# Startup of the even layer: order of the x and weight loads, chunk-split first projection on the tensor engine, and order of the vector engine's input forms and rotary work

A Trainium2 kernel in raw Bass, reviewed for correctness before it was run.

## The reference

~~~python
import jax, jax.numpy as jnp
from jax import lax
import numpy as np
D_MODEL = 1024
BATCH = 1
SEQ = 512
DEPTH = 2
RET_HEADS = 4
RET_DV = D_MODEL // (2 * RET_HEADS)
RET_DK = RET_DV // 2
RET_CHUNK = 128
ROPE_BASE = 10000.0
LRU_WIDTH = D_MODEL // 2
LRU_BLOCKS = 4
LRU_BW = LRU_WIDTH // LRU_BLOCKS
LRU_CONV = 4
LRU_C = 8.0
HG_HEADS = 8
HG_DK = D_MODEL // HG_HEADS
HG_DV = D_MODEL // HG_HEADS
HG_CHUNK = 32
N_EXPERTS = 16
N_GROUPS = 4
EXPERTS_PER_GROUP = N_EXPERTS // N_GROUPS
TOP_K = 2
D_EXPERT = 512
MOE_BLOCK = 128
DN_ALPHA = (2.0 * DEPTH) ** 0.25
DN_BETA = (8.0 * DEPTH) ** -0.25
N_EVEN = (DEPTH + 1) // 2
N_ODD = DEPTH // 2
LN_EPS = 1e-5
RMS_EPS = 1e-6
EVEN_SPLITS = (RET_HEADS * RET_DK,
               2 * RET_HEADS * RET_DK,
               2 * RET_HEADS * RET_DK + RET_HEADS * RET_DV,
               2 * RET_HEADS * RET_DK + 2 * RET_HEADS * RET_DV,
               2 * RET_HEADS * RET_DK + 2 * RET_HEADS * RET_DV + LRU_WIDTH)
EVEN_IN = 2 * RET_HEADS * RET_DK + 2 * RET_HEADS * RET_DV + 2 * LRU_WIDTH
EVEN_OUT = RET_HEADS * RET_DV + LRU_WIDTH
ODD_IN = 5 * D_MODEL
kernel_name = 'hybrid_retention_rglru_hgrn2_grouped_moe_encoder'
def _layer_norm(x, w, b):
    xf = x.astype(jnp.float32)
    mu = jnp.mean(xf, axis=-1, keepdims=True)
    var = jnp.mean(jnp.square(xf - mu), axis=-1, keepdims=True)
    return ((xf - mu) * lax.rsqrt(var + LN_EPS) * w + b).astype(x.dtype)
def _head_norm(x):
    mu = jnp.mean(x, axis=-1, keepdims=True)
    var = jnp.mean(jnp.square(x - mu), axis=-1, keepdims=True)
    return (x - mu) * lax.rsqrt(var + LN_EPS)
def _rms_norm(x, w):
    return x * lax.rsqrt(jnp.mean(jnp.square(x), axis=-1, keepdims=True) + RMS_EPS) * w.astype(jnp.float32)
def _rotary(x, pos):
    d = x.shape[-1]
    inv_freq = ROPE_BASE ** (-jnp.arange(0, d, 2, dtype=jnp.float32) / d)
    ang = pos.astype(jnp.float32)[:, None] * inv_freq[None, :]
    cos = jnp.cos(ang)[None, :, None, :]
    sin = jnp.sin(ang)[None, :, None, :]
    x1, x2 = x[..., 0::2], x[..., 1::2]
    return jnp.stack([x1 * cos - x2 * sin, x1 * sin + x2 * cos], axis=-1).reshape(x.shape)
def _retention_bidir(q, k, v):
    B, S, H, dk = q.shape
    dv = v.shape[-1]
    C = RET_CHUNK
    N = S // C
    log_gamma = jnp.log1p(-(2.0 ** (-5.0 - jnp.arange(H, dtype=jnp.float32))))
    qc = (q * dk ** -0.5).reshape(B, N, C, H, dk)
    kc = k.reshape(B, N, C, H, dk)
    vc = v.reshape(B, N, C, H, dv)
    idx = jnp.arange(C, dtype=jnp.float32)
    d_intra = jnp.exp(log_gamma[:, None, None] * jnp.abs(idx[:, None] - idx[None, :]))
    scores = jnp.einsum('bnihd,bnjhd->bnhij', qc, kc) * d_intra
    o = jnp.einsum('bnhij,bnjhe->bnihe', scores, vc)
    q_dec_f = jnp.exp(log_gamma[None, :] * (idx[:, None] + 1.0))
    k_dec_f = jnp.exp(log_gamma[None, :] * (C - 1.0 - idx[:, None]))
    q_dec_b = jnp.exp(log_gamma[None, :] * (C - idx[:, None]))
    k_dec_b = jnp.exp(log_gamma[None, :] * idx[:, None])
    chunk_dec = jnp.exp(log_gamma * C)[None, :, None, None]
    kv_f = jnp.einsum('bnjhd,jh,bnjhe->nbhde', kc, k_dec_f, vc)
    kv_b = jnp.einsum('bnjhd,jh,bnjhe->nbhde', kc, k_dec_b, vc)
    def step(state, kv):
        return state * chunk_dec + kv, state
    init = jnp.zeros((B, H, dk, dv), jnp.float32)
    _, st_f = lax.scan(step, init, kv_f)
    _, st_b = lax.scan(step, init, kv_b, reverse=True)
    o = (o + jnp.einsum('bnihd,ih,nbhde->bnihe', qc, q_dec_f, st_f)
           + jnp.einsum('bnihd,ih,nbhde->bnihe', qc, q_dec_b, st_b))
    return o.reshape(B, S, H, dv)
def _rglru_bidir(x, conv_w, conv_b, gate_w, gate_b, lam):
    B, S, W = x.shape
    lo = LRU_CONV // 2
    hi = LRU_CONV - 1 - lo
    xc = lax.conv_general_dilated(x, conv_w.astype(jnp.float32)[:, None, :], window_strides=(1,),
                                  padding=[(lo, hi)], dimension_numbers=('NWC', 'WIO', 'NWC'),
                                  feature_group_count=W) + conv_b.astype(jnp.float32)
    xb = xc.reshape(B, S, LRU_BLOCKS, LRU_BW)
    gates = jax.nn.sigmoid(jnp.einsum('bsnc,zgncd->zgbsnd', xb, gate_w.astype(jnp.float32))
                           + gate_b.astype(jnp.float32)[:, :, None, None])
    gates = gates.reshape(2, 2, B, S, W)
    r, i = gates[:, 0], gates[:, 1]
    log_a = -LRU_C * r * jax.nn.softplus(-lam.astype(jnp.float32))[:, None, None, :]
    a = jnp.exp(log_a)
    b = jnp.sqrt(-jnp.expm1(2.0 * log_a)) * (i * xc[None])
    def comb(left, right):
        a1, b1 = left
        a2, b2 = right
        return a1 * a2, a2 * b1 + b2
    _, h_f = lax.associative_scan(comb, (a[0], b[0]), axis=1)
    _, h_b = lax.associative_scan(comb, (a[1], b[1]), axis=1, reverse=True)
    return h_f + h_b
def _gla_chunks(q, k, v, log_f):
    B, S, H, dk = q.shape
    dv = v.shape[-1]
    C = HG_CHUNK
    N = S // C
    def to_chunks(t):
        return t.reshape(B, N, C, H, t.shape[-1]).transpose(1, 0, 3, 2, 4)
    causal = jnp.tril(jnp.ones((C, C), dtype=bool))[:, :, None]
    def step(state, inp):
        qc, kc, vc, gc = inp
        b = jnp.cumsum(gc, axis=2)
        diff = b[:, :, :, None, :] - b[:, :, None, :, :]
        decay = jnp.exp(jnp.where(causal, diff, -jnp.inf))
        attn = jnp.einsum('bhid,bhjd,bhijd->bhij', qc, kc, decay)
        o = (jnp.einsum('bhij,bhje->bhie', attn, vc)
             + jnp.einsum('bhid,bhde->bhie', qc * jnp.exp(b), state))
        b_last = b[:, :, -1]
        new_state = (state * jnp.exp(b_last)[..., None]
                     + jnp.einsum('bhjd,bhje->bhde', kc * jnp.exp(b_last[:, :, None, :] - b), vc))
        return new_state, o
    init = jnp.zeros((B, H, dk, dv), jnp.float32)
    _, o = lax.scan(step, init, (to_chunks(q), to_chunks(k), to_chunks(v), to_chunks(log_f)))
    return o.transpose(1, 0, 3, 2, 4).reshape(B, S, H, dv)
def _even_mixer(h, w_in, w_out, conv_w, conv_b, gate_w, gate_b, lam):
    B, S, _ = h.shape
    proj = (h @ w_in).astype(jnp.float32)
    q, k, v, g, xr, gr = jnp.split(proj, list(EVEN_SPLITS), axis=-1)
    pos = jnp.arange(S)
    q = _rotary(q.reshape(B, S, RET_HEADS, RET_DK), pos)
    k = _rotary(k.reshape(B, S, RET_HEADS, RET_DK), pos)
    v = v.reshape(B, S, RET_HEADS, RET_DV)
    ret = _head_norm(_retention_bidir(q, k, v)).reshape(B, S, RET_HEADS * RET_DV)
    ret_out = jax.nn.silu(g) * ret
    lru_out = _rglru_bidir(xr, conv_w, conv_b, gate_w, gate_b, lam) * jax.nn.gelu(gr)
    return jnp.concatenate([ret_out, lru_out], axis=-1).astype(h.dtype) @ w_out
def _odd_mixer(h, w_in, w_out, lower_bounds, norm_w, layer):
    B, S, _ = h.shape
    proj = (h @ w_in).astype(jnp.float32)
    q, v, z_f, z_b, g = jnp.split(proj, 5, axis=-1)
    lb_all = jnp.cumsum(jax.nn.softmax(lower_bounds.astype(jnp.float32), axis=0), axis=0)
    lb = lb_all[layer] - lb_all[0]
    def heads(t):
        return t.reshape(B, S, HG_HEADS, -1)
    def forget(z):
        log_f = jnp.logaddexp(jnp.log(lb), jnp.log1p(-lb) + jax.nn.log_sigmoid(z))
        key = (1.0 - lb) * jax.nn.sigmoid(-z)
        return heads(log_f), heads(key)
    qh = heads(jax.nn.silu(q)) * HG_DK ** -0.5
    vh = heads(v)
    lf_f, k_f = forget(z_f)
    lf_b, k_b = forget(z_b)
    o_f = _gla_chunks(qh, k_f, vh, lf_f)
    flip = lambda t: jnp.flip(t, axis=1)
    o_b = flip(_gla_chunks(flip(qh), flip(k_b), flip(vh), flip(lf_b)))
    o = _rms_norm((o_f + o_b).reshape(B, S, HG_HEADS * HG_DV), norm_w) * jax.nn.silu(g)
    return o.astype(h.dtype) @ w_out
def _moe(h, router_w, w_gate, w_up, w_down):
    B, S, D = h.shape
    T = B * S
    x = h.reshape(T, D)
    probs = jax.nn.softmax((x @ router_w).astype(jnp.float32), axis=-1)
    top_v, top_i = lax.top_k(probs.reshape(T, N_GROUPS, EXPERTS_PER_GROUP), TOP_K)
    g_sel = jnp.argmax(jnp.sum(top_v, axis=-1), axis=-1)
    tok = jnp.arange(T, dtype=jnp.int32)
    vals = top_v[tok, g_sel]
    eidx = top_i[tok, g_sel] + g_sel[:, None].astype(jnp.int32) * EXPERTS_PER_GROUP
    gates = vals / jnp.sum(vals, axis=-1, keepdims=True)
    A = T * TOP_K
    flat_e = eidx.reshape(A).astype(jnp.int32)
    flat_tok = jnp.repeat(tok, TOP_K)
    flat_g = gates.reshape(A)
    order = jnp.argsort(flat_e)
    se = flat_e[order]
    counts = jnp.bincount(flat_e, length=N_EXPERTS).astype(jnp.int32)
    padded = (counts + MOE_BLOCK - 1) // MOE_BLOCK * MOE_BLOCK
    start = jnp.cumsum(counts) - counts
    ends_p = jnp.cumsum(padded)
    pstart = ends_p - padded
    dest = pstart[se] + jnp.arange(A, dtype=jnp.int32) - start[se]
    P = (A + MOE_BLOCK - 1) // MOE_BLOCK * MOE_BLOCK + N_EXPERTS * MOE_BLOCK
    nb = P // MOE_BLOCK
    buf_tok = jnp.zeros((P,), jnp.int32).at[dest].set(flat_tok[order])
    buf_gate = jnp.zeros((P,), jnp.float32).at[dest].set(flat_g[order])
    block_start = jnp.arange(nb, dtype=jnp.int32) * MOE_BLOCK
    block_e = jnp.minimum(jnp.searchsorted(ends_p, block_start, side='right'), N_EXPERTS - 1)
    xb = x[buf_tok].reshape(nb, MOE_BLOCK, D)
    def expert_block(args):
        xblk, e = args
        hid = jax.nn.silu(xblk @ w_gate[e]) * (xblk @ w_up[e])
        return hid @ w_down[e]
    yb = lax.map(expert_block, (xb, block_e)).reshape(P, D)
    y = jnp.zeros((T, D), h.dtype).at[buf_tok].add(yb * buf_gate[:, None].astype(yb.dtype))
    return y.reshape(B, S, D)
def setup_inputs(seed: int = 0) -> dict:
    key = jax.random.key(seed)
    ks = jax.random.split(key, 18)
    f32 = jnp.float32
    def nrm(k, shape, scale):
        return jax.random.normal(k, shape, f32) * scale
    x = nrm(ks[0], (BATCH, SEQ, D_MODEL), 1.0)
    w_in_even = nrm(ks[1], (N_EVEN, D_MODEL, EVEN_IN), D_MODEL ** -0.5)
    w_out_even = nrm(ks[2], (N_EVEN, EVEN_OUT, D_MODEL), EVEN_OUT ** -0.5 * DN_BETA)
    lru_conv_w = nrm(ks[3], (N_EVEN, LRU_CONV, LRU_WIDTH), LRU_CONV ** -0.5)
    lru_conv_b = nrm(ks[4], (N_EVEN, LRU_WIDTH), 0.01)
    lru_gate_w = nrm(ks[5], (N_EVEN, 2, 2, LRU_BLOCKS, LRU_BW, LRU_BW), LRU_BW ** -0.5)
    lru_gate_b = nrm(ks[6], (N_EVEN, 2, 2, LRU_BLOCKS, LRU_BW), 0.01)
    u = jax.random.uniform(ks[7], (N_EVEN, 2, LRU_WIDTH), f32, 0.9, 0.999)
    a = u ** (1.0 / LRU_C)
    lru_lambda = jnp.log(a) - jnp.log1p(-a)
    w_in_odd = nrm(ks[8], (N_ODD, D_MODEL, ODD_IN), D_MODEL ** -0.5)
    w_out_odd = nrm(ks[9], (N_ODD, HG_HEADS * HG_DV, D_MODEL), (HG_HEADS * HG_DV) ** -0.5 * DN_BETA)
    hg_lower_bounds = nrm(ks[10], (DEPTH, HG_HEADS * HG_DK), 0.5)
    hg_norm_w = 1.0 + nrm(ks[11], (N_ODD, HG_HEADS * HG_DV), 0.02)
    ln_w = 1.0 + nrm(ks[12], (DEPTH, 2, D_MODEL), 0.02)
    ln_b = nrm(ks[13], (DEPTH, 2, D_MODEL), 0.02)
    router_w = nrm(ks[14], (D_MODEL, N_EXPERTS), D_MODEL ** -0.5)
    moe_w_gate = nrm(ks[15], (DEPTH, N_EXPERTS, D_MODEL, D_EXPERT), D_MODEL ** -0.5)
    moe_w_up = nrm(ks[16], (DEPTH, N_EXPERTS, D_MODEL, D_EXPERT), D_MODEL ** -0.5)
    moe_w_down = nrm(ks[17], (DEPTH, N_EXPERTS, D_EXPERT, D_MODEL), D_EXPERT ** -0.5 * DN_BETA)
    return {'x': x, 'w_in_even': w_in_even, 'w_out_even': w_out_even,
            'lru_conv_w': lru_conv_w, 'lru_conv_b': lru_conv_b,
            'lru_gate_w': lru_gate_w, 'lru_gate_b': lru_gate_b, 'lru_lambda': lru_lambda,
            'w_in_odd': w_in_odd, 'w_out_odd': w_out_odd,
            'hg_lower_bounds': hg_lower_bounds, 'hg_norm_w': hg_norm_w,
            'ln_w': ln_w, 'ln_b': ln_b, 'router_w': router_w,
            'moe_w_gate': moe_w_gate, 'moe_w_up': moe_w_up, 'moe_w_down': moe_w_down}
def reference(x, w_in_even, w_out_even, lru_conv_w, lru_conv_b, lru_gate_w, lru_gate_b,
              lru_lambda, w_in_odd, w_out_odd, hg_lower_bounds, hg_norm_w, ln_w, ln_b,
              router_w, moe_w_gate, moe_w_up, moe_w_down):
    h = x
    for layer in range(DEPTH):
        j = layer // 2
        if layer % 2 == 0:
            y = _even_mixer(h, w_in_even[j], w_out_even[j], lru_conv_w[j], lru_conv_b[j],
                            lru_gate_w[j], lru_gate_b[j], lru_lambda[j])
        else:
            y = _odd_mixer(h, w_in_odd[j], w_out_odd[j], hg_lower_bounds, hg_norm_w[j], layer)
        h = _layer_norm(DN_ALPHA * h + y, ln_w[layer, 0], ln_b[layer, 0])
        y = _moe(h, router_w, moe_w_gate[layer], moe_w_up[layer], moe_w_down[layer])
        h = _layer_norm(DN_ALPHA * h + y, ln_w[layer, 1], ln_b[layer, 1])
    return h
_drawn_inputs = setup_inputs
def setup_inputs(seed=0):
    import zlib
    import numpy as np
    out = dict(_drawn_inputs(seed))
    spreads = {}
    factors = {'lru_gate_b': 8.0, 'hg_norm_w': 5.338}
    for name, (base, spread) in spreads.items():
        noise = np.random.default_rng([zlib.crc32(name.encode()), seed]).standard_normal(out[name].shape)
        drawn = base * np.exp(spread * noise) if base else spread * noise
        out[name] = __import__('jax').numpy.asarray(drawn.astype(out[name].dtype))
    for name, factor in factors.items():
        out[name] = (out[name] * factor).astype(out[name].dtype)
    return out
~~~

## The kernel before

This version passed the check below.

Parts that the change does not touch are left out, as marked.

~~~python
from contextlib import ExitStack
import numpy as np
import concourse.bass as bass
from concourse import mybir
F32 = mybir.dt.float32
I32 = mybir.dt.int32
U32 = mybir.dt.uint32
ALU = mybir.AluOpType
ACT = mybir.ActivationFunctionType
AX = mybir.AxisListType
P = 128
D = 1024
T = 512
NT = T // P
ND = D // P
DEPTH = 2
HR, DKR = 4, 64
LRU_BLOCKS = 4
CONV = 4
HG = 8
NE, NG, EPG = 16, 4, 4
FE = 512
NF = FE // P
PADC = T + CONV
STRIP = 32
STRIPS = [2, 2] + [3, 3, 2] * 4 + [2, 2]
FIRST_STRIP = [sum(STRIPS[:p]) for p in range(NE)]
NU = sum(STRIPS) * STRIP // P
CAP, SMALL = 3 * STRIP, 2 * STRIP
BY_RANK = [2] + [p for p in range(3, NE) if STRIPS[p] == 3] + [p for p in range(3, NE) if STRIPS[p] == 2] + [0, 1]
WIDE = STRIPS.count(3)
MAXX = 12
LAST = NU - 1
ROUNDS = 3
GATE, UP, DOWN = range(3)
BUFFERS = 9
PER_ROUND = MAXX // ROUNDS
ALPHA = float((2.0 * DEPTH) ** 0.25)
LN_EPS, RMS_EPS = 1e-5, 1e-6
GELU_C = 2.0 * float(np.sqrt(2.0 / np.pi))
BIG = 65536.0
LEVELS = 7
R_CW, R_CB, R_GB, R_LAM, R_LB, R_NW, R_LNW, R_LNB, NROWS = 0, 16, 20, 36, 44, 60, 68, 84, 100
# ... lines 44 to 49 left out
IN_HALVES = (GATE, 0)
# ... lines 51 to 63 left out
HOME, REFILL, LOADS = homes()
EXTRA_HOME = (0, 3, 6)
PRODUCTS = (1, 2, 6, 7, 4, 3, 5)
SUMS = {1: ((1, 1), (0, 0)), 2: ((1, 1), (0, 1)), 3: ((0, 1), (1, 1)), 4: ((1, 1), (1, 0)), 5: ((0, 1), (0, 1))}
def constants():
# ... lines 69 to 83 left out
    return {
# ... lines 85 to 88 left out
        "c_iota": np.concatenate([
            np.tile(np.concatenate([np.arange(P), np.tri(EPG, k=-1).ravel(), favour,
# ... lines 91 to 94 left out
def encoder_kernel(nc, x, w_in_even, w_out_even, lru_conv_w, lru_conv_b, lru_gate_w, lru_gate_b,
# ... lines 96 to 98 left out
    with ExitStack() as ctx:
        def sb(name, shape, dt=F32):
            return ctx.enter_context(nc.sbuf_tensor(name, shape, dt))
        def sem(name):
            return ctx.enter_context(nc.semaphore(name))
        h = sb("h", [P, NT, D])
        hT = sb("hT", [P, ND, T])
        W = sb("W", [P, 24576])
        S = sb("S", [P, 18432])
# ... lines 108 to 120 left out
        ps = ctx.enter_context(nc.psum_tensor("ps", [P, 8, 512], F32))
# ... lines 122 to 141 left out
        W_GROUPS = [0, 1536, 2048, 1024, 512]
# ... lines 143 to 164 left out
        R = [W3(0, NT, 512), W3(4096, NT, 512)]
        IG = [W3(2048, NT, 512), W3(6144, NT, 512)]
# ... lines 167 to 169 left out
        OG = S3(8192, HG, T)
# ... lines 171 to 173 left out
        FF, TL = S3(14336, 2, T), S[:, 15360:16384]
# ... lines 175 to 203 left out
        xs = nc.dram_tensor("slot_rows", [(NU + MAXX) * P, D], F32, kind="Internal").ap()
        token_rows = nc.dram_tensor("token_rows", [T, D], F32, kind="Internal").ap()
# ... lines 206 to 223 left out
        T_ROUNDS, T_STORES, T_COPIES, T_ORDER = MAXX, MAXX + 1, MAXX + 2, 16
# ... lines 225 to 229 left out
        wout_in, lnp_in = sem("wout_in"), sem("lnp_in")
        win_first = wv_in = sems("first_or_v_weights_in", 2)
        zero_set, xs_zeroed = sem("zero_set"), sem("xs_zeroed")
        ring_in, masks_in = sems("ring_in", 2), sem("masks_in")
        half_gate = sem("first_gate_half_done")
        xg_in, buf_in = sems("xg_in", 2), [sems("weights_in0", BUFFERS), sems("weights_in1_or_x_or_win_in", BUFFERS)]
        x_in, win_in = buf_in[1][0:NT], buf_in[1][NT:NT + 5]
        def landed(L, n):
            return (n + L) * 16
        prmT, prmC = sem("prm_or_router_sums_in_psum"), sem("prm_copied_or_router_scaled")
        hT_ps, hT_done = sem("hT_in_psum"), sem("hT_copied")
        proj, proj_used, forms_done, added, g_sigm = (sem(n) for n in (
            "proj", "proj_used", "forms_done", "quarters_added", "g_sigmoid"))
        rotated, qkT_ps, qkT_done = sem("rotated"), sem("qkT_in_psum"), sem("qkT_copied")
        conv_done, gate_ps, gate_done = sem("conv_done"), sem("gate_in_psum"), sem("gate_done")
# ... lines 245 to 254 left out
        h_scaled, merged, summed = sem("h_scaled"), sem("rows_merged"), sem("last_rows_summed")
        last_built = sem("last_sel_built")
        logits_ps, logits_sub, logits_exp, mask_done, cum_ps, slots_done, sel_done, table_done = (sem(k) for k in (
            "logits_in_psum", "logits_sub", "logits_exp", "mask_done", "cum_or_rows_in_psum", "slots_or_row_at_done",
            "sel_or_lane_sel_done",
            "table_done"))
        side_ps, side_copied = sem("first_rows_or_last_sel_in_psum"), sem("first_rows_or_last_sel_copied")
        rows_out, gathered = sem("token_rows_out"), sems("gathered", NT)
        extra_sel = sems("extra_sel_built", 2)
        xgT_ps, xgT_done, gate_mm, up_mm, sig_done, act_mul, hid_done, hidT_ps, hidT_done, down_mm, y_copied = (
            sems(k, 2) for k in ("xgT_in_psum", "xgT_done", "gate_mm", "up_mm", "sig_done", "act_mul", "hid_done",
                                 "hidT_in_psum", "hidT_done", "down_mm", "y_copied"))
        y_stored = [sems(f"y_stored{L}", 2) for L in range(2)]
        v_ps, v_done, vh_done = sem("v_in_psum"), sem("v_copied"), sem("vh_copied")
        hproj, hproj_used, staged = sem("hproj"), sem("hproj_used"), sem("staged")
        prep_in, prepped, updated = sem("prep_inputs"), sem("prepped"), sem("updated")
        factors = sem("decay_and_keys_scaled")
        gram_ps, diag_done, level_done = sem("gram_in_psum"), sem("diag_done"), sem("level_done")
        off_ps, off_done = sem("off_in_psum"), sem("off_done")
        hpv_ps, hout_done, hsq_done, sq_added = (sem(n) for n in (
            "hpv_in_psum", "hout_done", "hsq_done", "sq_added"))
        keys_updated, keys_joined = sem("keys_updated"), sem("keys_joined")
        ssq_ps, rms_var, rms_std, rms_done = sem("ssq_in_psum"), sem("rms_var"), sem("rms_std"), sem("rms_done")
        stored = sem("out_stored")
        dve_order, pool_order = sem("dve_order"), sem("pool_order")
        block = ctx.enter_context(nc.Block())
        def made(pair, q, b):
            return NT + 14 * pair + 2 * q + b + 1
        def kept(pair, b):
            return NT + 2 * pair + b + 1
        def summed_up(pair, q, b):
            return 14 * pair + (2 * (q - 1) + b + 1 if q < 6 else 10 + 2 * b + 2)
        def places_of(u):
            return sorted({p for p in range(NE) if 4 * u < FIRST_STRIP[p] + STRIPS[p] and FIRST_STRIP[p] < 4 * u + 4})
        def strips(u):
            first, *rest = places_of(u)
            begin = [max(FIRST_STRIP[p] - 4 * u, 0) * STRIP for p in places_of(u)]
            if begin == [0, 64]:
                return ((0, 64, first), (64, 64, rest[0]))
            return tuple((a, STRIP, max(p for p, b in zip(places_of(u), begin) if b <= a)) for a in range(0, P, STRIP))
        def mixed(buf, s, first, n):
            return view(buf, first, [[2 * s, n // (2 * s)], [T + s, 2], [1, s]])
        @block.sync
        def _(sp):
            sp.dma_start(sq[:], c_sq.rearrange("p (a n) -> p a n", a=3)).then_inc(sq_in, 16)
            def rows_in(t):
                sp.dma_start(h[:, t, :], x[0, t * P:(t + 1) * P, :]).then_inc(x_in[t], 16)
            rows_in(0)
            for n, first in enumerate(W_GROUPS):
                src = w_in_even[0][:, first:first + 512].rearrange(rows, p=P)
                if n == 0:
                    for a in range(2):
                        sp.dma_start(w_grp[0][:, 2 * a:2 * a + 2, :], src[:, 2 * a:2 * a + 2, :]).then_inc(win_first[a], 16)
                    sp.dma_start(w_grp[0][:, 4:8, :], src[:, 4:8, :]).then_inc(win_in[0], 16)
                    for t in range(1, NT):
                        rows_in(t)
                else:
                    sp.dma_start(w_grp[n], src).then_inc(win_in[n], 16)
            sp.dma_start(decay[:, 0:2, :], c_decay[:, 0:2, :]).then_inc(gatew_in, 16)
            sp.dma_start(gate_w, lru_gate_w[0].rearrange("z g n c d -> c (z g n) d")).then_inc(gatew_in, 16)
            sp.wait_ge(zero_set, 1)
            unwritten = 1 + MAXX
            zrows = xs[LAST * P:(NU + MAXX) * P, :].rearrange("(p b) (q e) -> p (b q) e", p=P, e=256)
            for n in range(4):
                sp.dma_start(zrows[:, n * unwritten:(n + 1) * unwritten, :],
                             view(zero, 0, [[0, unwritten], [1, 256]])).then_inc(xs_zeroed, 16)
            sp.wait_ge(proj, made(1, 5, 1))
            sp.dma_start(decay[:, 2:4, :], c_decay[:, 2:4, :]).then_inc(gatew_in, 16)
            sp.wait_ge(proj, made(1, 6, 1))
            sp.dma_start(w_out0, w_out_even[0].rearrange(rows, p=P)).then_inc(wout_in, 16)
            for t in range(NT):
                sp.dma_start(h[:, t, :], x[0, t * P:(t + 1) * P, :]).then_inc(wout_in, 16)
            def norm_scale(n):
                sp.dma_start(lnw, ln_w[n // 2, n % 2].partition_broadcast(P)).then_inc(lnp_in, 16)
            def norm_shift(n):
                sp.dma_start(lnb, ln_b[n // 2, n % 2].partition_broadcast(P)).then_inc(lnp_in, 16)
            wgl, wul, wdl = (w.rearrange("l e (p c) n -> l e p c n", p=P) for w in (moe_w_gate, moe_w_up, moe_w_down))
            def expert(w, L, e):
                return w[L, bass.ds(e, 1)].rearrange("o p c n -> p (o c) n")
            def load(L, kind, e, b, part=slice(None)):
                sp.dma_start(weights(L, b, kind)[:, part, :], expert((wgl, wul, wdl)[kind], L, e)[:, part, :]
                             ).then_inc(buf_in[L][b], 16)
            def load_expert(L, p):
                for kind in (GATE, UP, DOWN):
                    load(L, kind, p, HOME[kind, p][0])
            def keep_rows(L):
                for t in range(NT):
                    sp.wait_ge(ln_done, 2 * L * NT + t + 1)
                    sp.dma_start(token_rows[t * P:(t + 1) * P, :], h[:, t, :]).then_inc(rows_out, 16)
            def moe_loads(L):
                keep_rows(L)
                norm_scale(2 * L + 1)
                norm_shift(2 * L + 1)
                sp.wait_ge(table_done, 2 * L + 1)
                expert_at = {}
                for u in range(NU):
                    for kind, done, count in ((GATE, gate_mm, u + 1), (UP, up_mm, u + 1), (DOWN, down_mm, 2 * u)):
                        pieces = REFILL.get((kind, u - 1 if kind == DOWN else u), [])
                        for _, p in pieces:
                            if p not in expert_at:
                                at = T_ORDER + BY_RANK.index(p)
                                expert_at[p] = sp.value_load(tbl[0:1, at:at + 1], min_val=0, max_val=NE - 1)
                        if pieces and (kind, u) == IN_HALVES:
                            sp.wait_ge(half_gate, L + 1)
                            for piece, p in pieces:
                                load(L, piece, expert_at[p], HOME[piece, p][0], slice(0, (ND, ND, NF)[piece] // 2))
                            sp.wait_ge(done[L], count)
                            for piece, p in pieces:
                                load(L, piece, expert_at[p], HOME[piece, p][0], slice((ND, ND, NF)[piece] // 2, None))
# ... lines 364 to 390 left out
            sp.wait_ge(op_ps, 2 * NT)
            load_expert(0, 2)
            moe_loads(0)
            w5 = w_in_odd[0].rearrange("(c p) (f h n) -> f h p c n", p=P, f=5, h=HG)
            def head_weights(hd, slot):
                for n, f in enumerate((0, 2, 3, 4)):
                    sp.dma_start(ring[slot][:, n], w5[f, bass.ds(hd, 1)].rearrange("o p c n -> p (o c) n")
                                 ).then_inc(ring_in[slot], 16)
            sp.wait_ge(ln_done, 2 * NT)
            head_weights(0, 0)
            sp.dma_start(masks, c_masks).then_inc(masks_in, 16)
            head_weights(1, 1)
            sp.wait_ge(v_ps, 2 * NT)
            sp.dma_start(w_out1, w_out_odd[0].rearrange(rows, p=P)).then_inc(wout_in, 16)
            with sp.Fori(2, HG - 1, 2) as hd:
                for k in range(2):
                    sp.wait_ge(hproj, (hd + k - 1) * 4)
                    head_weights(hd + k, k)
            sp.wait_ge(hout_done, HG)
            norm_scale(2)
            norm_shift(2)
            for k in range(2):
                load_expert(1, k)
            sp.wait_ge(op_ps, 4 * NT)
            load_expert(1, 2)
            moe_loads(1)
            for t in range(NT):
                if t < NT - 1:
                    sp.wait_ge(ln_done, 3 * NT + t + 1)
                else:
                    sp.wait_ge(ln_centred, NT)
                sp.dma_start(out[0, t * P:(t + 1) * P, :], h[:, t, :]).then_inc(stored, 16)
            sp.wait_ge(stored, 16 * NT)
        @block.tensor
        def _(pe):
            def turn_h(n, t, halves=(0, 1)):
                if n == 0:
                    pe.wait_ge(x_in[t], 16)
                elif n % 2:
                    pe.wait_ge((op_used, op_added)[n // 2], 2 * t + halves[-1] + 1)
                else:
                    pe.wait_ge(ln_done, (n - 1) * NT + t + 1)
                for half in halves:
                    for c in range(4):
                        last = pe.transpose(ps[:, (2 * t + half) % (4 if n == 0 else 8), c * P:(c + 1) * P],
                                            h[:, t, (half * 4 + c) * P:(half * 4 + c + 1) * P], ident)
                    last.then_inc(hT_ps, 1)
            def spin(bank, n):
                for _ in range(n):
                    pe.matmul(ps[:, bank, 0:3 * P], ident, sq[:].rearrange("p a n -> p (a n)"), start=True, stop=True)
            pe.wait_ge(sq_in, 16)
            spin(7, 1)
            turn_h(0, 0)
            def project(n):
                pe.wait_ge(hT_done, 2 * n + 2)
                for c in range(ND):
                    if n == 0 and c in (0, 2, 4):
                        pe.wait_ge((win_first[0], win_first[1], win_in[0])[c // 2], 16)
                    if n < NT - 1 and c == 5:
                        turn_h(0, n + 1)
                    last = pe.matmul(ps[:, 4 + n, :], hT[:, c, n * P:(n + 1) * P], w_grp[0][:, c, :],
                                     start=(c == 0), stop=(c == ND - 1))
                last.then_inc(proj, 1)
            def partial(pair, q, b, chunks=range(4)):
                p = PRODUCTS[q]
                xf, wf, bank = x_form[p], w_forms(pair)[p], bank_of(pair, q, b)
                for c in chunks:
                    if pair == 0:
                        for k in range(2):
                            m = 2 * b + k
                            last = pe.matmul(bank[:, k, :], wf[:, c, m * P:(m + 1) * P], xf[:, c, :],
                                             start=(c == 0 and k == 0), stop=(c == 3 and k == 1))
                    else:
                        last = pe.matmul(bank, xf[:, c, b * P:(b + 1) * P], wf[:, c, :], start=(c == 0), stop=(c == 3))
                if chunks[-1] == 3:
                    last.then_inc(proj, 1)
            def bank_free(pair, q, b):
                if pair == 0 and q < 2:
                    pe.wait_ge(proj_used, 2 * q + b + 1)
                elif q == 2:
                    pe.wait_ge(proj_used, kept(pair, b))
                elif q > 2:
                    pe.wait_ge(added, summed_up(pair, q - 2, b))
                else:
                    pe.wait_ge(added, summed_up(0, 5 + q, b))
            def turn_qk():
                pe.wait_ge(prmC, 1)
                for t in range(NT):
                    pe.wait_ge(rotated, t + 1)
                    for c in range(4):
                        last = pe.transpose(ps[:, t, c * P:(c + 1) * P], qk[:, t, c * P:(c + 1) * P], ident)
                    last.then_inc(qkT_ps, 1)
            def pair_products(pair, last_bank=True):
                for q in range(7):
                    if pair == 0 and q == 5:
                        turn_qk()
                    if q == 0:
                        pe.wait_ge(win_in[1 + 2 * pair], 16)
                    elif 2 <= q <= 4:
                        pe.wait_ge(forms_done, 3 * pair + q - 1)
                    for b in range(2):
                        if q < 6 or b == 0 or last_bank:
                            bank_free(pair, q, b)
                            partial(pair, q, b)
            for n in range(4):
                project(n)
            pe.wait_ge(prm_in, 16 * 11)
            pe.transpose(ps[:, 0, 0:NROWS], prm_rows[0:NROWS], ident[0:NROWS, 0:NROWS]
                         ).then_inc(prmT, 1)
            def router_sums(L, bank):
                pe.wait_ge(tab_in, 48 + 16 * L)
                pe.wait_ge(prmC, 1)
                for c in range(ND):
                    a = R_LNW + ND * L + c
                    last = pe.matmul(ps[0:2, bank, 0:NE], prm[:, a:a + R_LNB - R_LNW + 1:R_LNB - R_LNW], rw[:, c, :],
                                     start=(c == 0), stop=(c == ND - 1))
                last.then_inc(prmT, 1)
            def router_spread(L, bank):
                pe.wait_ge(prmC, 2 * L + 2)
                pe.matmul(ps[:, bank, 2 * NE:4 * NE], ones[0:2, :], terms[0:2, 2:4, :].rearrange("p a e -> p (a e)"),
                          start=True, stop=True).then_inc(prmT, 1)
            pair_products(0)
            pe.wait_ge(qkT_done, NT)
            pe.wait_ge(gatew_in, 32)
            pe.wait_ge(conv_done, NT)
            for k in range(16):
                n, zg = k // 4, k % 4
                if k >= 4:
                    pe.wait_ge(gate_done, k - 3)
                pe.matmul(ps[:, k % 4, :], gate_w[:, zg * 4 + n, :], xc[:, n, :], start=True, stop=True
                          ).then_inc(gate_ps, 1)
            pair_products(1, last_bank=False)
            def scores(m):
                pair, j = m // NT, m % NT
                if m < 2:
                    pe.wait_ge(gate_done, 16)
                else:
                    pe.wait_ge(prob_done, 2 * (m - 1))
                for half in range(2):
                    lo = DKR * half
                    pe.matmul(ps[:, 2 * (m % 2) + half, :], qkT[lo:lo + DKR, 2 + pair, j * P:(j + 1) * P],
                              qkT[lo:lo + DKR, pair, :], start=True, stop=True).then_inc(score_ps, 1)
            def score_values(hd, tiles):
                pe.wait_ge(prob_done, 2 * (hd // 2 * NT + NT - 1) + hd % 2 + 1)
                for t in tiles:
                    for j in range(NT):
                        last = pe.matmul(ps[:, 4 + hd, t * P:(t + 1) * P], prob[hd][:, j, t * P:(t + 1) * P],
                                         v0[:, j, hd * P:(hd + 1) * P], start=(j == 0), stop=(j == NT - 1))
                if tiles[-1] == NT - 1:
                    last.then_inc(pv_ps, 1)
            scores(0)
            scores(1)
            bank_free(1, 6, 1)
            partial(1, 6, 1, (0, 1))
            scores(2)
            partial(1, 6, 1, (2,))
            scores(3)
            partial(1, 6, 1, (3,))
            scores(4)
# ... lines 550 to 559 left out
            def out_project(k, srcT, w, tiles, start, stop):
                t, half = k // 2, k % 2
                for c in tiles:
                    last = pe.matmul(ps[:, k, :], srcT[:, c, t * P:(t + 1) * P], w[:, c, half * 512:(half + 1) * 512],
                                     start=(start and c == tiles[0]), stop=(stop and c == tiles[-1]))
                return last
            def logits(L, t, chunks=range(ND)):
                pe.wait_ge(hT_done, (2 * L + 1) * 2 * NT + 2 * t + (1 if chunks[-1] < ND // 2 else 2))
                for c in chunks:
                    last = pe.matmul(ps[:, 2, t * NE:(t + 1) * NE], hT[:, c, t * P:(t + 1) * P], rw[:, c, :],
                                     start=(c == 0), stop=(c == ND - 1))
                if chunks[-1] == ND - 1:
                    last.then_inc(logits_ps, 1)
            def logit_parts(L):
# ... lines 574 to 586 left out
            def last_logits(L):
                turn_h(2 * L + 1, NT - 1, (1,))
                logits(L, NT - 1, range(4))
                logits(L, NT - 1, range(4, ND))
# ... lines 591 to 597 left out
            def moe(L):
# ... lines 599 to 627 left out
                def product(u, bank, kind, done):
                    arrived(kind, u)
                    for c in range(ND):
                        if kind == GATE and u == 0 and c == 5:
                            rows_of_slots()
                        for a, n, p in strips(u):
                            last = pe.matmul(ps[a:a + n, bank, :], xgT[:, c, a:a + n], home(kind, p)[:, c, :],
                                             start=(c == 0), stop=(c == ND - 1))
                        if (kind, u) == IN_HALVES and c == ND // 2 - 1:
                            last.then_inc(half_gate, 1)
                    last.then_inc(done[L], 1)
# ... lines 639 to 689 left out
                for u in range(LAST):
# ... lines 691 to 698 left out
                    if u == 3:
# ... lines 700 to 702 left out
                        last.then_inc(side_ps, 1)
                    if L == 0 and u == 6:
                        router_sums(1, 7)
                    if L == 0 and u == 7:
                        router_spread(1, 7)
                down(LAST - 1)
# ... lines 709 to 754 left out
            for k in range(2 * NT):
# ... lines 756 to 763 left out
                else:
                    out_project(k, mixT, w_out0, range(4), True, False)
                    logit_parts(0)
                    turn_h(1, NT - 1, (0,))
                    out_project(k, mixT, w_out0, range(4, ND), False, True).then_inc(op_ps, 1)
                    fold_parts(0)
                if k == 5:
                    turn_h(1, 0)
                if k == 6:
                    turn_h(1, 1)
                    turn_h(1, 2)
            last_logits(0)
            spin(1, 6)
            router(0)
            moe(0)
            turn_h(2, 0)
            for t in range(NT):
                pe.wait_ge(hT_done, 4 * NT + 2 * t + 2)
                for k in (2 * t, 2 * t + 1):
                    if k % 2 and t + 1 < NT:
                        turn_h(2, t + 1)
                    for c in range(ND):
                        if k == 0 and c in (0, 4):
                            pe.wait_ge(wv_in[c // 4], 32)
                        last = pe.matmul(ps[:, k, :], hT[:, c, t * P:(t + 1) * P],
# ... lines 789 to 886 left out
            for k in range(2 * NT):
# ... lines 888 to 896 left out
                else:
                    pe.wait_ge(rms_var, 1)
                    out_project(k, OG, w_out1, range(4), True, False)
                    logit_parts(1)
                    turn_h(3, NT - 1, (0,))
                    out_project(k, OG, w_out1, range(4, HG), False, True).then_inc(op_ps, 1)
                    fold_parts(1)
                if k == 5:
                    turn_h(3, 0)
                if k == 6:
                    turn_h(3, 1)
                    turn_h(3, 2)
            last_logits(1)
            spin(1, 6)
# ... lines 911 to 913 left out
        def _(act):
# ... lines 915 to 936 left out
            for n in range(NT):
                act.wait_ge(proj, n + 1)
                copy(qk[:, n, :], ps[:, 4 + n, :]).then_inc(proj_used, 1)
            act.wait_ge(prmT, 1)
            copy(prm[:], ps[:, 0, 0:NROWS]).then_inc(prmC, 1)
            def keep(pair, b):
                act.wait_ge(proj, made(pair, 0, b))
                copy(quarter(pair, 1, 1, b), bank_of(pair, 0, b)).then_inc(proj_used, 1)
            act.wait_ge(zero_set, 2)
# ... lines 946 to 1074 left out
            def stage(hd, f, first=False):
                act.wait_ge(hproj, hd * 4 + f + 1)
                if not first and f == 0:
                    act.wait_ge(prepped, hd)
                bank = ps[:, f % 2, :]
# ... lines 1080 to 1166 left out
        def _(dve):
            v = nc.vector
            count = [0]
            def done(ins):
                count[0] += 1
                ins.then_inc(dve_order, 1)
                dve.wait_ge(dve_order, count[0])
            for k in range(2 * NT):
                dve.wait_ge(hT_ps, k + 1)
                v.tensor_copy(hT[:, 4 * (k % 2):4 * (k % 2) + 4, (k // 2) * P:(k // 2 + 1) * P],
                              ps[:, k % 4, :].rearrange("p (c n) -> p c n", c=4)).then_inc(hT_done, 1)
            dve.wait_ge(tab_in, 48)
            pairs = [[DKR, 2 * HR], [2, DKR // 2]]
            tmp = [view(qkT, 256 * n, [[DKR // 2, 2 * HR], [1, DKR // 2]]) for n in range(4)]
            def rotate(t):
                dve.wait_ge(proj_used, t + 1)
                if t > 0:
                    dve.wait_ge(rotated, t)
                x1, x2 = view(qk, t * 512, pairs), view(qk, t * 512 + 1, pairs)
                cos, sin = (view(rot[:], (2 * t + n) * (DKR // 2), [[0, 2 * HR], [1, DKR // 2]]) for n in range(2))
                v.tensor_tensor(tmp[0], x1, cos, ALU.mult)
                v.tensor_tensor(tmp[1], x2, sin, ALU.mult)
                v.tensor_tensor(tmp[2], x1, sin, ALU.mult)
                done(v.tensor_tensor(tmp[3], x2, cos, ALU.mult))
                v.tensor_tensor(x1, tmp[0], tmp[1], ALU.subtract)
                v.tensor_tensor(x2, tmp[2], tmp[3], ALU.add).then_inc(rotated, 1)
            def weight_forms(pair):
                wf, b12 = w_forms(pair), w_grp[2 + 2 * pair][:, 0:4, :]
                dve.wait_ge(win_in[1 + 2 * pair], 16)
                dve.wait_ge(win_in[2 + 2 * pair], 16)
                done(v.tensor_tensor(wf[5], b12, wf[1], ALU.subtract))
                v.tensor_tensor(wf[6], wf[3], wf[5], ALU.subtract).then_inc(forms_done, 1)
                if pair == 0:
                    v.tensor_tensor(x_form[7], x_part[0][0], x_part[1][0], ALU.subtract)
                v.tensor_tensor(wf[7], wf[3], b12, ALU.subtract).then_inc(forms_done, 1)
            def last_form(pair):
                wf = w_forms(pair)
                dve.wait_ge(proj, made(pair, 1, 1))
                dve.wait_ge(forms_done, 3 * pair + 1)
                v.tensor_tensor(wf[4], wf[2], wf[6], ALU.subtract).then_inc(forms_done, 1)
            def gather_up(pair, q, b):
                old, new = SUMS[q]
                dve.wait_ge(proj, made(pair, q, b))
                if q < 3:
                    dve.wait_ge(proj_used, kept(pair, b))
                if q > 2:
                    dve.wait_ge(added, summed_up(pair, (2, 3, 2)[q - 3], b))
                v.tensor_tensor(quarter(pair, *new, b), bank_of(pair, q, b), quarter(pair, *old, b), ALU.add
                                ).then_inc(added, 1)
            def gather_last(pair, b):
                dve.wait_ge(proj, made(pair, 6, b))
                dve.wait_ge(added, summed_up(pair, 5, b))
                for i in range(2):
                    to = quarter(pair, i, 1, b)
                    v.tensor_tensor(to, bank_of(pair, 6, b), to, ALU.add).then_inc(added, 1)
            for t in range(NT - 1):
                rotate(t)
            done(v.tensor_tensor(x_form[5], x_part[1][0], x_part[1][1], ALU.add))
            done(v.tensor_tensor(x_form[6], x_form[5], x_part[0][0], ALU.subtract))
            v.tensor_tensor(x_form[3], x_part[0][1], x_form[6], ALU.subtract)
            rotate(NT - 1)
            dve.wait_ge(proj, NT)
            weight_forms(0)
            def router_terms(L):
                dve.wait_ge(tab_in, 48 + 16 * L)
                dve.wait_ge(prmT, 2 + 2 * L)
                v.tensor_tensor(terms[0:2, 2:4, :], view(ps[0:2, 7, 0:NE], 0, [[0, 2], [1, NE]]),
                                view(ident[0:2], 0, [[1, 2], [0, NE]]), ALU.mult)
                v.tensor_tensor(rw[:, 0:ND, :], rw[:, 0:ND, :], view(prm[:], R_LNW + ND * L, [[1, ND], [0, NE]]), ALU.mult
                                ).then_inc(prmC, 1)
            def spread_terms(L):
                dve.wait_ge(prmT, 3 + 2 * L)
                v.tensor_scalar(terms[:, 0, :], ps[:, 7, 2 * NE:3 * NE], -1.0, None, ALU.mult)
                v.tensor_copy(terms[:, 1, :], ps[:, 7, 3 * NE:4 * NE])
            dve.wait_ge(prmC, 1)
            lam = prm[:, R_LAM:R_LAM + 8]
            v.scalar_tensor_tensor(col("lam"), lam, -1.0, lam, ALU.mult, ALU.max).then_inc(prm_sub, 1)
            lb0, lb1 = prm[:, R_LB:R_LB + 8], prm[:, R_LB + 8:R_LB + 16]
            done(v.tensor_tensor(col("lbm"), lb0, lb1, ALU.max))
            v.tensor_tensor(col("lbe", 0, 8), lb0, col("lbm"), ALU.subtract)
            v.tensor_tensor(col("lbe", 8, 8), lb1, col("lbm"), ALU.subtract).then_inc(prm_sub, 1)
            def convolve(n):
                def tap(j):
                    return prm[:, R_CW + 4 * j + n:R_CW + 4 * j + n + 1]
                dve.wait_ge(added, summed_up(0, 4, n // 2))
                done(v.tensor_scalar(xc[:, n, :], xrp[:, n, 0:T], tap(0), prm[:, R_CB + n:R_CB + n + 1],
                                     ALU.mult, ALU.add))
                for j in (1, 2, 3):
                    ins = v.scalar_tensor_tensor(xc[:, n, :], xrp[:, n, j:j + T], tap(j), xc[:, n, :], ALU.mult, ALU.add)
                    if j < 3:
                        done(ins)
                ins.then_inc(conv_done, 1)
            for b in range(2):
                gather_up(0, 1, b)
            last_form(0)
            for b in range(2):
                gather_up(0, 2, b)
            weight_forms(1)
            for b in range(2):
                gather_up(0, 3, b)
            dve.wait_ge(prm_exp, 1)
            done(v.tensor_scalar(col("w"), col("lam"), 2.0, None, ALU.add))
            done(v.reciprocal(col("w"), col("w")))
            done(v.tensor_tensor(col("w"), col("w"), col("lam"), ALU.mult))
            done(v.tensor_tensor(col("w2"), col("w"), col("w"), ALU.mult))
            done(v.tensor_scalar(col("p"), col("w2"), 1.0 / 15, None, ALU.mult))
            for n in (13, 11, 9, 7, 5, 3):
                done(v.scalar_tensor_tensor(col("p"), col("p"), 1.0 / n, col("w2"), ALU.add, ALU.mult))
            done(v.scalar_tensor_tensor(col("p"), col("p"), 1.0, col("w"), ALU.add, ALU.mult))
            done(v.tensor_scalar(col("w2"), lam, -1.0, 0.0, ALU.mult, ALU.max))
            done(v.scalar_tensor_tensor(col("p"), col("p"), 2.0, col("w2"), ALU.mult, ALU.add))
            v.tensor_scalar(col("negc"), col("p"), -8.0, None, ALU.mult)
            v.tensor_scalar(col("c"), col("p"), 8.0, None, ALU.mult).then_inc(lam_c, 1)
            dve.wait_ge(prm_exp, 2)
# ... lines 1281 to 1334 left out
            def lru_output():
                dve.wait_ge(scanned, 2)
                done(v.tensor_tensor(R[0], R[0], R[1], ALU.add))
                dve.wait_ge(proj, made(1, 6, 1))
                v.tensor_tensor(mixT[:, 4:8, :], R[0], gr, ALU.mult).then_inc(lru_done, 1)
            def head_statistics(hd):
# ... lines 1341 to 1447 left out
            def norm_moe(L):
# ... lines 1449 to 1456 left out
                def norm(t):
# ... lines 1458 to 1462 left out
                    statistics(2 * L + 1, t)
                    centre(2 * L + 1, t, ln_centred if L == 1 and t < NT - 1 else None)
                    if L == 0:
                        shift(t)
# ... lines 1467 to 1507 left out
            def route(L):
# ... lines 1509 to 1576 left out
                slots = ((r_sel, r_first[:, 0:NT]), (r_d, r_first[:, NT:2 * NT]))
                v.tensor_reduce(r_first[:, 0:NT], by_token(r_sel), AX.X, ALU.min)
                done(v.tensor_reduce(r_first[:, NT:2 * NT], by_token(r_d), AX.X, ALU.max))
                for k, (_, slot) in enumerate(slots):
# ... lines 1581 to 1614 left out
                done(v.tensor_reduce(r_tb[0:1, 0:MAXX], b3, AX.X, ALU.add))
                done(v.tensor_scalar(r_tb[0:1, 0:MAXX], r_tb[0:1, 0:MAXX], float(NE - 1), None, ALU.min))
                extra, n = r_end[0:1, NE - 1:NE], r_tb[0:1, T_ROUNDS:T_ROUNDS + 1]
                done(v.tensor_scalar(n, extra, 1.0, None, ALU.is_ge))
# ... lines 1619 to 1645 left out
            def moe(L):
# ... lines 1647 to 1676 left out
                for u in range(1, NU):
# ... lines 1678 to 1683 left out
                    elif u == 4:
                        last_gates_turned(L)
                    elif L == 0 and u == 6:
                        router_terms(1)
                    elif L == 0 and u == 7:
                        spread_terms(1)
                dve.wait_ge(table_done, 2 * L + 2)
# ... lines 1691 to 1860 left out
_INS = ['x', 'w_in_even', 'w_out_even', 'lru_conv_w', 'lru_conv_b', 'lru_gate_w', 'lru_gate_b', 'lru_lambda',
        'w_in_odd', 'w_out_odd', 'hg_lower_bounds', 'hg_norm_w', 'ln_w', 'ln_b', 'router_w',
        'moe_w_gate', 'moe_w_up', 'moe_w_down']
def kernel(**inputs):
# ... lines 1865 to 1870 left out
    for name, a in everything:
        a = np.ascontiguousarray(a)
        arrays[name] = a
        handles[name] = nc.dram_tensor(name, a.shape, mybir.dt.from_np(a.dtype), kind="ExternalInput").ap()
    handles["out"] = nc.dram_tensor("out", (1, T, D), F32, kind="ExternalOutput").ap()
# ... lines 1876 to 1879 left out
~~~

## The change

The low chunks of the first projection should run on all row tiles before the last weight piece has landed, instead of stalling on the whole weight group. Row loads are interleaved with the weight pieces. `project` takes a chunk range, so the low four chunks of all four token tiles run between the transposes and the high four follow when the last weight piece is in. Since the first `proj` now arrives later, the vector engine builds the `x_form` combinations first and rotates all four tiles afterwards.

~~~diff
--- before.py
+++ after.py
@@ -304,11 +304,11 @@
                 src = w_in_even[0][:, first:first + 512].rearrange(rows, p=P)
                 if n == 0:
                     for a in range(2):
                         sp.dma_start(w_grp[0][:, 2 * a:2 * a + 2, :], src[:, 2 * a:2 * a + 2, :]).then_inc(win_first[a], 16)
+                        rows_in(a + 1)
+                    rows_in(3)
                     sp.dma_start(w_grp[0][:, 4:8, :], src[:, 4:8, :]).then_inc(win_in[0], 16)
-                    for t in range(1, NT):
-                        rows_in(t)
                 else:
                     sp.dma_start(w_grp[n], src).then_inc(win_in[n], 16)
             sp.dma_start(decay[:, 0:2, :], c_decay[:, 0:2, :]).then_inc(gatew_in, 16)
             sp.dma_start(gate_w, lru_gate_w[0].rearrange("z g n c d -> c (z g n) d")).then_inc(gatew_in, 16)
@@ -440,18 +440,16 @@
                     pe.matmul(ps[:, bank, 0:3 * P], ident, sq[:].rearrange("p a n -> p (a n)"), start=True, stop=True)
             pe.wait_ge(sq_in, 16)
             spin(7, 1)
             turn_h(0, 0)
-            def project(n):
+            def project(n, chunks):
+                pe.wait_ge((win_first[0], win_first[1], win_in[0])[min(chunks[-1] // 2, 2)], 16)
                 pe.wait_ge(hT_done, 2 * n + 2)
-                for c in range(ND):
-                    if n == 0 and c in (0, 2, 4):
-                        pe.wait_ge((win_first[0], win_first[1], win_in[0])[c // 2], 16)
-                    if n < NT - 1 and c == 5:
-                        turn_h(0, n + 1)
+                for c in chunks:
                     last = pe.matmul(ps[:, 4 + n, :], hT[:, c, n * P:(n + 1) * P], w_grp[0][:, c, :],
                                      start=(c == 0), stop=(c == ND - 1))
-                last.then_inc(proj, 1)
+                if chunks[-1] == ND - 1:
+                    last.then_inc(proj, 1)
             def partial(pair, q, b, chunks=range(4)):
                 p = PRODUCTS[q]
                 xf, wf, bank = x_form[p], w_forms(pair)[p], bank_of(pair, q, b)
                 for c in chunks:
@@ -491,10 +489,20 @@
                     for b in range(2):
                         if q < 6 or b == 0 or last_bank:
                             bank_free(pair, q, b)
                             partial(pair, q, b)
-            for n in range(4):
-                project(n)
+            project(0, (0, 1))
+            turn_h(0, 1)
+            project(0, (2, 3))
+            project(1, (0, 1))
+            turn_h(0, 2)
+            project(1, (2, 3))
+            project(2, (0, 1))
+            turn_h(0, 3)
+            project(2, (2, 3))
+            project(3, range(4))
+            for n in range(NT):
+                project(n, range(4, ND))
             pe.wait_ge(prm_in, 16 * 11)
             pe.transpose(ps[:, 0, 0:NROWS], prm_rows[0:NROWS], ident[0:NROWS, 0:NROWS]
                          ).then_inc(prmT, 1)
             def router_sums(L, bank):
@@ -1218,14 +1226,13 @@
                 dve.wait_ge(added, summed_up(pair, 5, b))
                 for i in range(2):
                     to = quarter(pair, i, 1, b)
                     v.tensor_tensor(to, bank_of(pair, 6, b), to, ALU.add).then_inc(added, 1)
-            for t in range(NT - 1):
-                rotate(t)
             done(v.tensor_tensor(x_form[5], x_part[1][0], x_part[1][1], ALU.add))
             done(v.tensor_tensor(x_form[6], x_form[5], x_part[0][0], ALU.subtract))
             v.tensor_tensor(x_form[3], x_part[0][1], x_form[6], ALU.subtract)
-            rotate(NT - 1)
+            for t in range(NT):
+                rotate(t)
             dve.wait_ge(proj, NT)
             weight_forms(0)
             def router_terms(L):
                 dve.wait_ge(tab_in, 48 + 16 * L)
~~~

## The check

The check is the build for the chip, then a run in the instruction-level simulator with its race detector on. The run must end, and the outputs must be finite and agree with the reference within bounds. The ways it can end:

A. it passes
B. a data race: two accesses to the same memory (SBUF, PSUM or DRAM) that nothing orders, a PSUM bank conflict among them
C. a semaphore race: a wait that different increments can meet, or an increment or clear that is not ordered with a wait and can change what the wait sees
D. deadlock or hang: instructions wait on each other for ever, whether the build finds the cycle, the simulator stops, or the run times out
E. NaN or inf turns up in an output or on the way
F. wrong values: finite, but they differ from the reference by more than the check allows
G. a read of memory that was never written or still holds another tile's data, or an access out of bounds
H. the build refuses the kernel: no space, an operand or instruction that the hardware rules do not allow, or a check of the builder such as low-precision accumulation
I. the chip stops the program with an error

## The review, before the run

**Loads on SP.** The new order is row 0, weight chunks 0–1, row 1, chunks 2–3, row 2, row 3, chunks 4–7. Each of `x_in[0..3]`, `win_first[0..1]` and `win_in[0]` still gets exactly one 16 from these loads. Safe.

**Weight waits on PE.** The index `min(chunks[-1] // 2, 2)` gives 0 for (0,1), 1 for (2,3), and 2 for 4–7. `project(3, range(4))` waits only on `win_first[1]`, but PE waited on `win_first[0]` earlier in the same stream. Safe.

**Transpose banks.** Tiles 0 and 2 use banks 0 and 1; tiles 1 and 3 use banks 2 and 3. `turn_h(0, 2)` follows `project(1, (0, 1))`, which waits for `hT_done` 4. `turn_h(0, 3)` follows `project(2, (0, 1))`, which waits for 6. Both banks have been copied out before they are rewritten. The `prm` transpose into bank 0 comes after the wait for 8. Safe.

**Accumulation.** Four groups are open at once, one per bank 4–7. `start` is at c == 0 only and `stop` at c == 7 only. Per the Trainium skill's PSUM page, a first matmul clears bits only in its own bank, so the groups do not disturb each other. `spin(7, 1)` precedes bank 7's start. Safe.

**`proj` and `proj_used`.** `proj` is raised only when `chunks[-1] == ND - 1`, four times, in order n = 0..3. ACT waits for n + 1 and copies bank 4 + n. PE needs nothing from the rotations until it has raised `proj` all four times, and from other engines `rotate` needs only `proj_used`. There is no cycle.

**Writes of the forms.** If the forms reuse `h`, DVE has seen `hT_ps` 8, so every transpose has finished reading `h`. The forms outlive the rotations, so they cannot share the `tmp` space in `qkT`.

**Reads of the forms: `hT` on DVE.** This is the doubtful place. The opening DVE loop writes `hT` with `v.tensor_copy(...).then_inc(hT_done, 1)`. Only `dve.wait_ge(tab_in, 48)` now stands between that loop and `done(v.tensor_tensor(x_form[5], x_part[1][0], x_part[1][1], ALU.add))`.

By the Winograd pattern, `x_part[1][*]` is tokens 256–511 in both contraction halves. It therefore includes tokens 384–511, written by copies k = 6 and k = 7.

Earlier copies are covered. The wait for `hT_ps` 7 implies that PE passed its `hT_done` 6 wait, so copies k = 0..5 are finished. `hT_ps` 8 is raised by the second half of the same `turn_h(0, 3)`, so it proves nothing about k = 6 or k = 7. DVE waits on neither `hT_done` nor `dve_order` before the read. `tab_in` counts table loads, which say nothing about these copies unless the unseen issuer delays them behind `hT_done`, which is unlikely.

In the old order, `rotate(0..2)` came first. Each held `done(v.tensor_tensor(tmp[3], ...))`, whose `dve_order` wait retired everything earlier on DVE, the copies included. Moving the rotations below removed that fence.

Queue order is not enough: the Trainium skill's VectorE page says the drain does not make a same-engine read-after-write safe without a semaphore. The kernel itself fences such cases, for example `dve.wait_ge(forms_done, 3 * pair + 1)` in `last_form` and the `added` waits in `gather_up`. The race detector should report the `hT` write of copy 6 or 7 against the `x_form[5]` read.

**After that read.** `done` on `x_form[5]` and `x_form[6]` orders the later forms, `x_form[7]` included. `rotate` keeps its own `rotated` wait. Safe.

**Numerics.** The same products are summed per bank in the same chunk order.

**Least trust:** the first `x_form[5]` instruction directly after the `hT` copy loop.

A 0.08, B 0.86, C 0.01, D 0.01, E 0.01, F 0.01, G 0.01, H 0.01, I 0.00

Forecast: B

## The result

The version failed with a data race.

~~~text
RaceCondition: Single-core race (core 0)
READ(hT) without proper synchronization with prior op WRITE(hT) which is DVE instruction #7, but this READ is only synchronized with DVE instructions through #6.
Prior Instruction I-5340 : DVE TensorCopy wait:S[hT_in_psum]>=7 out=[dt.float32@hT_set+384:[[4096, 128], [512, 4], [1, 128]]] in=[dt.float32@ps_set+1024:[[4096, 128], [1, 512]]]  update:S[hT_copied]++1
Current Instruction I-5344 : DVE TensorTensor wait:S[tab_in]>=48 out=[dt.float32@S_set+15888:[[18432, 128], [1, 1024]]] in=[dt.float32@hT_set+256:[[4096, 128], [512, 4], [1, 256]], dt.float32@hT_set+2304:[[4096, 128], [512, 4], [1, 256]]] op=AluOpType.add  update:S[dve_order]++1
~~~

## The repair

A later version passed the same check. Against the failing version:

~~~diff
--- before.py
+++ after.py
@@ -1221,18 +1221,19 @@
                     dve.wait_ge(added, summed_up(pair, (2, 3, 2)[q - 3], b))
                 v.tensor_tensor(quarter(pair, *new, b), bank_of(pair, q, b), quarter(pair, *old, b), ALU.add
                                 ).then_inc(added, 1)
             def gather_last(pair, b):
                 dve.wait_ge(proj, made(pair, 6, b))
                 dve.wait_ge(added, summed_up(pair, 5, b))
                 for i in range(2):
                     to = quarter(pair, i, 1, b)
                     v.tensor_tensor(to, bank_of(pair, 6, b), to, ALU.add).then_inc(added, 1)
+            dve.wait_ge(hT_done, 2 * NT)
             done(v.tensor_tensor(x_form[5], x_part[1][0], x_part[1][1], ALU.add))
             done(v.tensor_tensor(x_form[6], x_form[5], x_part[0][0], ALU.subtract))
             v.tensor_tensor(x_form[3], x_part[0][1], x_form[6], ALU.subtract)
             for t in range(NT):
                 rotate(t)
             dve.wait_ge(proj, NT)
             weight_forms(0)
             def router_terms(L):
                 dve.wait_ge(tab_in, 48 + 16 * L)
~~~

## Why

The fault is a same-engine read-after-write on `hT` in the vector engine's opening code. The change moved the rotations below the input forms. That left nothing but `dve.wait_ge(tab_in, 48)` between the eight copies into `hT` and the first form, `done(v.tensor_tensor(x_form[5], x_part[1][0], x_part[1][1], ALU.add))`.

**The two instructions.** The prior instruction waits for `S[hT_in_psum]>=7`, and the loop waits for `k + 1`, so it is trip k = 6. Its output `hT_set+384` with `[512, 4], [1, 128]` is chunks 0–3, columns 384–511, which is the first half of token tile 3. Its source `ps_set+1024` is bank 2, which is 6 % 4. Counted from one it is DVE instruction #7.

The current instruction reads `hT_set+256` and `hT_set+2304`, each `[512, 4], [1, 256]`. The first is chunks 0–3, columns 256–511. The second starts at 4 · 512 + 256, so it is chunks 4–7, the same columns. The first input overlaps the block that trip 6 wrote.

**Why ordering ends at #6.** PE runs `project(2, (0, 1))`, whose wait is `2 * n + 2` = 6 on `hT_done`, and then `turn_h(0, 3)`, which raises `hT_ps` to 7 and 8. A DVE wait for `hT_ps` 7 or 8 therefore proves that copies k = 0..5, instructions #1 to #6, have finished, and no more. DVE waited neither for its own `hT_done` nor for `dve_order` before the read. The tool gave `tab_in` no credit beyond #6.

The same count leaves trip k = 7 (#8) unordered against the second input. The report names only #7.

**What the change removed.** Before, `rotate(0)` came between the copies and the forms. Its `done(v.tensor_tensor(tmp[3], x2, cos, ALU.mult))` made DVE wait for a later DVE instruction to complete, which covers the copies before it. The rotation code never mentions `hT`, so the fence was a side effect of its position.

PE's old order also had the wait for 6 in `project(2)` ahead of `turn_h(0, 3)`. The bound of six was already there, so neither the chunk split nor the reordered loads created the fault.

**The repair.** The only added line is `dve.wait_ge(hT_done, 2 * NT)`. Each copy carries `.then_inc(hT_done, 1)`, so the value 8 means that all eight copies have completed. It covers #7 and #8 together.

This cures the fault, because it waits on the completion increments of the writers themselves. It cannot deadlock here: the eight copies precede it on DVE, and the PE transposes that feed them do not depend on the forms. `project`, the load order and the position of the rotations stay as in the failing version, and that later version passed the same check.

Putting `rotate(0)` back in front of the forms should also restore the fence; that arrangement with the new `project` order was not run. The evidence does not show whether the simulated values were wrong, since the race is all that was reported.

## On a chip

It may do harm: the Trainium skill's VectorE page says the drain does not make a same-engine read-after-write safe, and reports a stale tail when an op reads what the op directly before it wrote, a stale read that one intervening DVE op removes. The copy the tool names, #7, has #8 between it and the read, so the closer match is #8, which directly precedes the form that reads its block. Nothing shown settles whether this access order would in fact read stale data, since the form reaches the last-written columns only at the end of its stream.

## The review in hindsight

The forecast and the named instruction were right. The deciding step was to ask what a wait for `hT_ps` 7 proves: PE had passed its `hT_done` 6 wait, so copies k = 0..5 were finished, while `hT_ps` 8 "proves nothing about k = 6 or k = 7". That is the tool's "only synchronized with DVE instructions through #6", worked out from the code.

The other half was to see that the moved `rotate` calls had carried the `dve_order` wait that protected the forms. The column range of `x_part[1][*]` was inferred from the product pattern, and the tool's addresses confirm it.

The review says that each of `rotate(0..2)` held such a wait; the `done` in `rotate(0)` alone already covered all eight copies.

## What to carry to other kernels

When work is moved within one engine's stream, list the completion waits that sat inside the moved block and ask which later reads relied on them, even where the block never touches those buffers. For a read of data that the same engine wrote, look for a wait on that engine's own completion increment. A wait on the producer that feeds the writes proves by itself no more than the copies whose completion that producer had waited for, directly or through others, before its increment, so count that number. Where a buffer already has a "copied" semaphore, check that a wait for the count of all its writes so far stands in front of the first local reader, and that no other increments can make up that count.
